# First complete version of the gated conformer, pooling and FFN block as one hand-synchronised five-engine program with split float32r matmuls

A Trainium2 kernel in raw Bass, reviewed for correctness before it was run.

## The reference

~~~python
import jax, jax.numpy as jnp
from jax import lax
import numpy as np
D_MODEL = 1024
BATCH = 1
SEQ = 1024
DEPTH = 1
CONV_DIM = D_MODEL
CONV_KERNEL = 31
POOL_DIM = D_MODEL
POOL_WINDOWS = (2, 4, 8, 16)
N_POOL_GROUPS = len(POOL_WINDOWS)
POOL_GROUP_DIM = POOL_DIM // N_POOL_GROUPS
POOL_OUT_GROUP_DIM = D_MODEL // N_POOL_GROUPS
D_FF = 2816
FFN_KERNEL = 3
IN_COLS = 2 * CONV_DIM + POOL_DIM + 2 * D_MODEL
EPS = 1e-6
kernel_name = "hybrid_gated_conformer_pool_block"
def rmsnorm(x, g):
    xf = x.astype(jnp.float32)
    y = xf * lax.rsqrt(jnp.mean(xf * xf, axis=-1, keepdims=True) + EPS)
    return (y * g.astype(jnp.float32)).astype(x.dtype)
def layernorm(x, g, b):
    xf = x.astype(jnp.float32)
    mu = jnp.mean(xf, axis=-1, keepdims=True)
    var = jnp.mean(jnp.square(xf - mu), axis=-1, keepdims=True)
    y = (xf - mu) * lax.rsqrt(var + EPS)
    return (y * g.astype(jnp.float32) + b.astype(jnp.float32)).astype(x.dtype)
def causal_dwconv(x, w, b):
    k, c = w.shape
    xp = jnp.pad(x, ((0, 0), (k - 1, 0), (0, 0)))
    y = lax.conv_general_dilated(
        xp, w[:, None, :].astype(x.dtype), window_strides=(1,), padding="VALID",
        dimension_numbers=("NWC", "WIO", "NWC"), feature_group_count=c)
    return y + b
def conformer_conv_branch(val, gate, dw_w, dw_b, ln_g, ln_b, w_out):
    u = val * jax.nn.sigmoid(gate)
    u = causal_dwconv(u, dw_w, dw_b)
    u = layernorm(u, ln_g, ln_b)
    u = jax.nn.silu(u)
    return jnp.einsum("bsc,cd->bsd", u, w_out)
def pool_branch(u, w_groups, scale):
    b, s, _ = u.shape
    uf = u.astype(jnp.float32).reshape(b, s, N_POOL_GROUPS, POOL_GROUP_DIM)
    cs = jnp.cumsum(uf, axis=1)
    pos1 = jnp.arange(1, s + 1, dtype=jnp.float32)[None, :, None]
    outs = []
    for g, w in enumerate(POOL_WINDOWS):
        c = cs[:, :, g]
        lag = jnp.pad(c[:, : s - w], ((0, 0), (w, 0), (0, 0)))
        cnt = jnp.minimum(pos1, float(w))
        outs.append((c - lag) / cnt - uf[:, :, g])
    pooled = jnp.stack(outs, axis=2).astype(u.dtype)
    y = jnp.einsum("bsgc,gcd->bsgd", pooled, w_groups).reshape(b, s, D_MODEL)
    return y * scale
def gdfn(h, w_up, dw_w, dw_b, w_down):
    u = jnp.einsum("bsd,df->bsf", h, w_up)
    u = causal_dwconv(u, dw_w, dw_b)
    a, g = jnp.split(u, 2, axis=-1)
    return jnp.einsum("bsf,fd->bsd", jax.nn.gelu(a) * g, w_down)
def setup_inputs(seed: int = 0) -> dict:
    key = jax.random.key(seed)
    ks = jax.random.split(key, 20)
    f32 = jnp.float32
    nrm = lambda k, shape: jax.random.normal(k, shape, f32)
    L, D = DEPTH, D_MODEL
    return {
        "x": nrm(ks[0], (BATCH, SEQ, D)),
        "w_in": nrm(ks[1], (L, D, IN_COLS)) * D ** -0.5,
        "b_in": nrm(ks[2], (L, IN_COLS)) * 0.02,
        "conv_dw_w": nrm(ks[3], (L, CONV_KERNEL, CONV_DIM)) * CONV_KERNEL ** -0.5,
        "conv_dw_b": nrm(ks[4], (L, CONV_DIM)) * 0.02,
        "conv_ln_g": 1.0 + 0.05 * nrm(ks[5], (L, CONV_DIM)),
        "conv_ln_b": 0.02 * nrm(ks[6], (L, CONV_DIM)),
        "conv_w_out": nrm(ks[7], (L, CONV_DIM, D)) * CONV_DIM ** -0.5,
        "pool_w": nrm(ks[8], (L, N_POOL_GROUPS, POOL_GROUP_DIM, POOL_OUT_GROUP_DIM)) * POOL_GROUP_DIM ** -0.5,
        "pool_scale": 1.0 + 0.05 * nrm(ks[9], (L, D)),
        "mix_w_out": nrm(ks[10], (L, D, D)) * D ** -0.5,
        "norm_mix": 1.0 + 0.05 * nrm(ks[11], (L, D)),
        "ffn_w_up": nrm(ks[12], (L, D, 2 * D_FF)) * D ** -0.5,
        "ffn_dw_w": nrm(ks[13], (L, FFN_KERNEL, 2 * D_FF)) * FFN_KERNEL ** -0.5,
        "ffn_dw_b": nrm(ks[14], (L, 2 * D_FF)) * 0.02,
        "ffn_w_down": nrm(ks[15], (L, D_FF, D)) * D_FF ** -0.5,
        "norm_ffn": 1.0 + 0.05 * nrm(ks[16], (L, D)),
        "norm_final": 1.0 + 0.05 * nrm(ks[17], (D,)),
    }
def reference(x, w_in, b_in, conv_dw_w, conv_dw_b, conv_ln_g, conv_ln_b, conv_w_out,
              pool_w, pool_scale, mix_w_out, norm_mix, ffn_w_up, ffn_dw_w, ffn_dw_b,
              ffn_w_down, norm_ffn, norm_final):
    c0 = CONV_DIM
    c1 = 2 * CONV_DIM
    c2 = c1 + POOL_DIM
    c3 = c2 + D_MODEL
    for l in range(DEPTH):
        h = rmsnorm(x, norm_mix[l])
        proj = jnp.einsum("bsd,dc->bsc", h, w_in[l]) + b_in[l]
        conv_val, conv_gate = proj[..., :c0], proj[..., c0:c1]
        pool_in = proj[..., c1:c2]
        gate_a = jax.nn.sigmoid(proj[..., c2:c3])
        gate_b = jax.nn.sigmoid(proj[..., c3:])
        ya = conformer_conv_branch(conv_val, conv_gate, conv_dw_w[l], conv_dw_b[l],
                                   conv_ln_g[l], conv_ln_b[l], conv_w_out[l])
        yb = pool_branch(pool_in, pool_w[l], pool_scale[l])
        merged = gate_a * ya + gate_b * yb
        x = x + jnp.einsum("bsd,de->bse", merged, mix_w_out[l])
        h = rmsnorm(x, norm_ffn[l])
        x = x + gdfn(h, ffn_w_up[l], ffn_dw_w[l], ffn_dw_b[l], ffn_w_down[l])
    return rmsnorm(x, norm_final)
_drawn_inputs = setup_inputs
def setup_inputs(seed=0):
    import zlib
    import numpy as np
    out = dict(_drawn_inputs(seed))
    spreads = {}
    factors = {'b_in': 6.445,
     'conv_dw_b': 4.413,
     'conv_ln_g': 2.858,
     'conv_ln_b': 8.0,
     'ffn_dw_b': 4.066,
     'pool_scale': 3.492,
     'norm_ffn': 2.711}
    for name, (base, spread) in spreads.items():
        noise = np.random.default_rng([zlib.crc32(name.encode()), seed]).standard_normal(out[name].shape)
        drawn = base * np.exp(spread * noise) if base else spread * noise
        out[name] = __import__('jax').numpy.asarray(drawn.astype(out[name].dtype))
    for name, factor in factors.items():
        out[name] = (out[name] * factor).astype(out[name].dtype)
    return out
~~~

## The kernel

A first version; none has passed the check yet.

The kernel keeps the whole 1024 by 1024 activation on chip with channels on partitions. It streams 122 weight chunks through two raw buffers, and GpSimd splits each into a rounded high part and a low remainder. Every large product is then three float32r matmuls, which approach fp32 accuracy. Norm statistics come from ones-matmuls, the depthwise convolutions run as shifted multiply-adds on VectorE, and each FFN down projection is interleaved with the next up projection. All ordering is by explicit counting semaphores, and `cv`/`cv_r` and `ga`/`ga_r` are two dtypes of the same bytes.

~~~python
EPS = 1e-6
P = 128
SEQ = 1024
HALF = SEQ // 2
DM = 1024
KT = DM // P
TAPS = 31
PAD = TAPS - 1
WINDOWS = (2, 4, 8, 16)
NG = len(WINDOWS)
WPAD = max(WINDOWS)
D_FF = 2816
FT = D_FF // P
CH = 8 * P
CHUNK_PAIRS = 2
STEPS = FT // CHUNK_PAIRS
_cols = {}
_n = 0
for _name, _w in (("b_in", 5 * KT), ("conv_w", KT * TAPS), ("conv_b", KT), ("ln_g", KT), ("ln_b", KT),
                  ("scale", KT), ("norm_mix", KT), ("norm_ffn", KT), ("norm_final", KT),
                  ("ffn_w", 2 * FT * 3), ("ffn_b", 2 * FT), ("edge", NG * WPAD)):
    _cols[_name] = _n
    _n += _w
NPAR = _n
N_POOL = 0
N_CONV = N_POOL + KT
N_GATE_A = N_CONV + 3 * KT
N_OUT = N_GATE_A + KT
N_MIX = N_OUT + KT
N_FFN = N_MIX + KT
UPC = 2 * CHUNK_PAIRS
DNC = 2
NCHUNKS = N_FFN + STEPS * (UPC + DNC)
def build(nc, xT, wstream, pool_w, params, outT):
    import concourse.bass as bass
    from concourse import mybir
    from contextlib import ExitStack
    f32, f32r = mybir.dt.float32, mybir.dt.float32r
    ACT = mybir.ActivationFunctionType
    ALU = mybir.AluOpType
    ctx = ExitStack()
    with ctx:
        def sb(name, cols, dt=f32):
            return ctx.enter_context(nc.sbuf_tensor(name, [P, cols], dt))
        def two_views(name_f32, name_f32r, cols):
            with nc.sbuf_tensor(name_f32, [P, cols], f32) as plain:
                pass
            return plain, sb(name_f32r, cols, f32r)
        def sem(name):
            return ctx.enter_context(nc.semaphore(name))
        TS = KT * SEQ
        h_hi, h_lo = sb("h_hi", TS, f32r), sb("h_lo", TS, f32r)
        res = sb("res", TS)
        cv, cv_r = two_views("cv", "cv_r", TS)
        ga, ga_r = two_views("ga", "ga_r", TS)
        raw = sb("raw", 2 * CH)
        w_hi, w_lo = sb("w_hi", 2 * CH, f32r), sb("w_lo", 2 * CH, f32r)
        tmp = sb("tmp", 4 * SEQ)
        par = sb("par", NPAR)
        ones = sb("ones", P)
        ident = sb("ident", P)
        small = sb("small", 64)
        ps = ctx.enter_context(nc.psum_tensor("ps", [P, 4 * SEQ], f32))
        def slot(n, a=0, b=SEQ):
            return ps[:, n * SEQ + a:n * SEQ + b]
        def tile(t, i, a=0, b=SEQ):
            return t[:, bass.ds(i * SEQ + a, b - a)]
        def par1(name, i):
            return par[:, bass.ds(i + _cols[name], 1)]
        GL = tmp[:, 0:PAD + SEQ]
        csum = tmp[:, PAD + SEQ:PAD + 2 * SEQ]
        ln_sq = [tmp[:, 0:SEQ], tmp[:, 2080:2080 + SEQ]]
        ln_diag = csum
        nsq = [tmp[:, i * HALF:(i + 1) * HALF] for i in range(2)]
        nt = [tmp[:, (2 + i) * HALF:(3 + i) * HALF] for i in range(2)]
        ndiag = tmp[:, 4 * HALF:5 * HALF]
        acc_a = [tmp[:, i * SEQ:(i + 1) * SEQ] for i in range(2)]
        acc_b = [tmp[:, (2 + i) * SEQ:(3 + i) * SEQ] for i in range(2)]
        XW = WPAD + SEQ
        px = [cv[:, i * XW:(i + 1) * XW] for i in range(2)]
        pst = [cv[:, (2 + i) * XW:(3 + i) * XW] for i in range(2)]
        pw_raw = cv[:, 4 * XW:4 * XW + 2 * CH]
        pp_hi = [ga_r[:, i * SEQ:(i + 1) * SEQ] for i in range(2)]
        pp_lo = [ga_r[:, (2 + i) * SEQ:(3 + i) * SEQ] for i in range(2)]
        pw_hi, pw_lo = ga_r[:, 4 * SEQ:6 * SEQ], ga_r[:, 6 * SEQ:8 * SEQ]
        par_loaded, pw_loaded, xre_loaded, out_stored = (sem(n) for n in ("par_loaded", "pw_loaded", "xre_loaded", "out_stored"))
        x_loaded = [sem(f"x_loaded{h}") for h in range(2)]
        raw_loaded = [sem(f"raw_loaded{s}") for s in range(2)]
        split_go, w_hi_done, w_split, w_used = sem("split_go"), sem("w_hi_done"), sem("w_split"), sem("w_used")
        consts = sem("consts")
        names = ("sq", "sqmm", "ss", "std", "rinv", "diag", "bc", "val", "hi", "lo")
        norm_sem = {(tag, h): {n: sem(f"{tag}{h}_{n}") for n in names}
                    for tag in ("n1", "n2", "nf") for h in range(2)}
        pw_hi_done, pw_lo_done = sem("pw_hi_done"), sem("pw_lo_done")
        p_in, p_dve, p_hi, p_lo, pool_mm, yb_done = (sem(n) for n in ("p_in", "p_dve", "p_hi", "p_lo", "pool_mm", "yb_done"))
        sig_gate, sig_gb, glu_done, conv_step, cv_done, cs_done, gb_done = (
            sem(n) for n in ("sig_gate", "sig_gb", "glu_done", "conv_step", "cv_done", "cs_done", "gb_done"))
        pads = sem("pads")
        sa_done = sem("sa_done")
        ln_mean, ln_d, ln_sqd, ln_sqmm, ln_ss, ln_std, ln_rinv, ln_dg, ln_bc, ln_n, ln_z, z_hi, z_lo = (
            sem(n) for n in ("ln_mean", "ln_d", "ln_sqd", "ln_sqmm", "ln_ss", "ln_std", "ln_rinv", "ln_dg",
                             "ln_bc", "ln_n", "ln_z", "z_hi", "z_lo"))
        co_a, co_m, co_hi, co_lo = (sem(n) for n in ("co_a", "co_m", "co_hi", "co_lo"))
        x1_done = sem("x1_done")
        f_acca, f_accb, f_ca1, f_ca, f_cb1, f_cb, f_gelu, f_g, f_hi, f_lo, dn_mm, dn_ev = (
            sem(n) for n in ("f_acca", "f_accb", "f_ca1", "f_ca", "f_cb1", "f_cb", "f_gelu", "f_g", "f_hi", "f_lo", "dn_mm", "dn_ev"))
        block = ctx.enter_context(nc.Block())
        def wait(eng, s, v):
            if not (isinstance(v, int) and v <= 0):
                eng.wait_ge(s, v)
        @block.sync
        def _(sp):
            sp.dma_start(par[:, :], params).then_inc(par_loaded, 16)
            for h in range(2):
                sp.dma_start(res[:, :].rearrange("p (k n) -> p k n", k=KT)[:, :, h * HALF:(h + 1) * HALF],
                             xT.rearrange("(k p) n -> p k n", p=P)[:, :, h * HALF:(h + 1) * HALF]).then_inc(x_loaded[h], 16)
                if h == 0:
                    for s in range(2):
                        sp.dma_start(raw[:, s * CH:(s + 1) * CH], wstream[s * P:(s + 1) * P, :]).then_inc(raw_loaded[s], 16)
            sp.dma_start(pw_raw, pool_w).then_inc(pw_loaded, 16)
            with sp.Fori(1, NCHUNKS // 2) as i:
                for s in range(2):
                    sp.wait_ge(w_split, 2 * i + s - 1)
                    sp.dma_start(raw[:, s * CH:(s + 1) * CH],
                                 wstream[bass.ds((2 * i + s) * P, P), :]).then_inc(raw_loaded[s], 16)
            for h in range(2):
                for q in range(2):
                    sp.wait_ge(norm_sem["nf", h]["val"], 4 * (q + 1))
                    sp.dma_start(
                        outT.rearrange("(k p) n -> p k n", p=P)[:, 4 * q:4 * q + 4, h * HALF:(h + 1) * HALF],
                        res[:, :].rearrange("p (k n) -> p k n", k=KT)[:, 4 * q:4 * q + 4, h * HALF:(h + 1) * HALF],
                    ).then_inc(out_stored, 16)
            sp.wait_ge(out_stored, 64)
        @block.gpsimd
        def _(pool):
            pool.memset(ones[:, :], 1.0).then_inc(consts, 1)
            pool.memset(small[:, 60:61], EPS).then_inc(consts, 1)
            pool.memset(ident[:, :], 0.0).then_inc(consts, 1)
            pool.wait_ge(consts, 3)
            pool.affine_select(out=ident[:, :], in_=ident[:, :], compare_op=ALU.not_equal, fill=1.0,
                               base=0, pattern=[[-1, P]], channel_multiplier=1).then_inc(consts, 1)
            def split(n, s, i):
                pool.wait_ge(raw_loaded[s], 16 * (i + 1))
                wait(pool, w_used, n - 1)
                pool.sem_inc(split_go, 1)
                r, hi, lo = (t[:, s * CH:(s + 1) * CH] for t in (raw, w_hi, w_lo))
                pool.tensor_copy(hi, r).then_inc(w_hi_done, 1)
                pool.wait_ge(w_hi_done, n + 1)
                pool.tensor_tensor(lo, r, hi.bitcast(f32), ALU.subtract).then_inc(w_split, 1)
            for s in range(2):
                split(s, s, 0)
            with pool.Fori(1, NCHUNKS // 2) as i:
                for s in range(2):
                    split(2 * i + s, s, i)
        @block.scalar
        def _(act):
            eps = small[:, 60:61]
            def norm(tag, h, ready, ready_val, split):
                z = norm_sem[tag, h]
                for k in range(KT):
                    act.wait_ge(ready, ready_val(k))
                    if k >= 2:
                        act.wait_ge(z["sqmm"], k - 1)
                    act.activation(nsq[k % 2], tile(res, k, h * HALF, (h + 1) * HALF), ACT.Square).then_inc(z["sq"], 1)
                act.wait_ge(z["ss"], 1)
                act.activation(small[:, 8 * h:8 * h + 4], slot(2 + h, 0, 4), ACT.Sqrt, bias=eps, scale=1.0 / DM).then_inc(z["std"], 1)
            def norm_hi(tag, h):
                z = norm_sem[tag, h]
                for k in range(KT):
                    act.wait_ge(z["val"], k + 1)
                    act.activation(tile(h_hi, k, h * HALF, (h + 1) * HALF), nt[k % 2], ACT.Copy).then_inc(z["hi"], 1)
            act.wait_ge(consts, 4)
            norm("n1", 0, x_loaded[0], lambda k: 16, True)
            act.wait_ge(par_loaded, 16)
            norm_hi("n1", 0)
            norm("n1", 1, x_loaded[1], lambda k: 16, True)
            norm_hi("n1", 1)
            act.wait_ge(pw_loaded, 16)
            act.activation(pw_hi, pw_raw, ACT.Copy).then_inc(pw_hi_done, 1)
            def pool_in(g):
                for j in range(2):
                    act.wait_ge(w_used, N_POOL + 2 * g + j + 1)
                    wait(act, p_lo, 2 * g)
                    act.activation(px[j][:, WPAD:], slot(j), ACT.Identity, bias=par1("b_in", 2 * KT + 2 * g + j)).then_inc(p_in, 1)
            def pool_hi(g):
                for j in range(2):
                    act.wait_ge(p_dve, 2 * g + j + 1)
                    wait(act, pool_mm, 2 * g)
                    act.activation(pp_hi[j], px[j][:, WPAD:], ACT.Copy).then_inc(p_hi, 1)
            def pool_out(g):
                for m in range(2):
                    act.wait_ge(pool_mm, 2 * g + m + 1)
                    act.activation(tile(res, 2 * g + m), slot(2 + m), ACT.Copy, scale=par1("scale", 2 * g + m)).then_inc(yb_done, 1)
            pool_in(0)
            pool_hi(0)
            with act.Fori(1, NG) as g:
                pool_in(g)
                pool_out(g - 1)
                pool_hi(g)
            def gates(c, first=False):
                act.wait_ge(w_used, N_CONV + 3 * c + 2)
                if first:
                    act.wait_ge(p_lo, 2 * NG)
                act.activation(tile(cv, c), slot(1), ACT.Sigmoid, bias=par1("b_in", KT + c)).then_inc(sig_gate, 1)
                if first:
                    pool_out(NG - 1)
                act.wait_ge(w_used, N_CONV + 3 * c + 3)
                act.activation(slot(2), slot(2), ACT.Sigmoid, bias=par1("b_in", 4 * KT + c)).then_inc(sig_gb, 1)
            gates(0, True)
            with act.Fori(1, KT) as c:
                gates(c)
            def gate_a(i):
                for j in range(2):
                    act.wait_ge(w_used, N_GATE_A + 2 * i + j + 1)
                    act.activation(tile(ga, 2 * i + j), slot(j), ACT.Sigmoid, bias=par1("b_in", 3 * KT + 2 * i + j)).then_inc(sa_done, 1)
            act.wait_ge(pool_mm, 2 * NG)
            with act.Fori(0, KT // 2 - 1) as i:
                gate_a(i)
            for c in range(KT):
                act.wait_ge(ln_d, c + 1)
                if c >= 2:
                    act.wait_ge(ln_sqmm, c - 1)
                act.activation(ln_sq[c % 2], tile(cv, c), ACT.Square).then_inc(ln_sqd, 1)
            gate_a(KT // 2 - 1)
            act.wait_ge(ln_ss, 1)
            act.activation(small[:, 16:16 + KT], slot(3, 0, KT), ACT.Sqrt, bias=eps, scale=1.0 / DM).then_inc(ln_std, 1)
            with act.Fori(0, KT) as c:
                act.wait_ge(ln_n, c + 1)
                act.activation(tile(cv, c), tile(cv, c), ACT.Silu, bias=par1("ln_b", c), scale=par1("ln_g", c)).then_inc(ln_z, 1)
                act.wait_ge(w_used, N_OUT)
                act.wait_ge(ln_z, c + 1)
                act.activation(tile(h_hi, c), tile(cv, c), ACT.Copy).then_inc(z_hi, 1)
            act.wait_ge(z_lo, KT)
            xr = xT.rearrange("(k p) n -> p k n", p=P)
            with act.Fori(0, KT // 2) as i:
                for j in range(2):
                    act.wait_ge(co_m, 2 * i + j + 1)
                    act.activation(tile(cv_r, 2 * i + j), tile(res, 2 * i + j), ACT.Copy).then_inc(co_hi, 1)
                act.wait_ge(co_lo, 2 * i + 2)
                act.dma_start(res[:, bass.ds(2 * i * SEQ, 2 * SEQ)].rearrange("p (k n) -> p k n", k=2),
                              xr[:, bass.ds(2 * i, 2), :]).then_inc(xre_loaded, 16)
            for h in range(2):
                norm("n2", h, x1_done, lambda k: k + 1, True)
                norm_hi("n2", h)
            def up(p, s, gs, n, dn_need):
                act.wait_ge(w_used, n + 1)
                wait(act, f_g, p - 1)
                act.activation(acc_a[s], slot(2 * s), ACT.Identity, bias=par1("ffn_b", p), scale=par1("ffn_w", p * 3 + 2)).then_inc(f_acca, 1)
                act.wait_ge(f_ca, p + 1)
                act.activation(acc_a[s], acc_a[s], ACT.Gelu_apprx_tanh).then_inc(f_gelu, 1)
                act.wait_ge(w_used, n + 2)
                wait(act, f_lo, p - 1)
                act.activation(acc_b[s], slot(2 * s + 1), ACT.Identity, bias=par1("ffn_b", p + FT), scale=par1("ffn_w", (p + FT) * 3 + 2)).then_inc(f_accb, 1)
                act.wait_ge(f_g, p + 1)
                if dn_need is not None:
                    act.wait_ge(w_used, dn_need)
                act.activation(tile(cv_r, gs), acc_b[s], ACT.Copy).then_inc(f_hi, 1)
            up(0, 0, 0, N_FFN, None)
            up(1, 1, 1, N_FFN + 2, None)
            def ffn(i):
                n = N_FFN + UPC + 12 * i
                for s in range(2):
                    up(4 * i + 2 + s, s, 2 + s, n + 2 * s, None if isinstance(i, int) else n)
                for s in range(2):
                    up(4 * i + 4 + s, s, s, n + 6 + 2 * s, n + 6)
            ffn(0)
            with act.Fori(1, STEPS // 2) as i:
                ffn(i)
            for h in range(2):
                norm("nf", h, dn_ev, lambda k: 8 * (STEPS - 1) + k + 1, False)
        @block.vector
        def _(dve):
            def norm_stat(tag, h):
                z = norm_sem[tag, h]
                dve.wait_ge(z["std"], 1)
                dve.reciprocal(small[:, 8 * h + 4:8 * h + 8], small[:, 8 * h:8 * h + 4]).then_inc(z["rinv"], 1)
                dve.wait_ge(z["rinv"], 1)
                if h:
                    dve.wait_ge(norm_sem[tag, 0]["bc"], 1)
                for j in range(4):
                    dve.tensor_scalar(ndiag[:, j * P:(j + 1) * P], ident[:, :], small[:, 8 * h + 4 + j:8 * h + 5 + j], None,
                                      ALU.mult).then_inc(z["diag"], 1)
            def norm(tag, h, gain):
                z = norm_sem[tag, h]
                norm_stat(tag, h)
                dve.wait_ge(z["bc"], 1)
                r = (h * HALF, (h + 1) * HALF)
                for k in range(KT):
                    if k >= 2:
                        dve.wait_ge(z["lo"], k - 1)
                    dve.scalar_tensor_tensor(out=nt[k % 2], in0=tile(res, k, *r), scalar=par1(gain, k),
                                             in1=slot(2 + h, HALF, SEQ), op0=ALU.mult, op1=ALU.mult).then_inc(z["val"], 1)
                    if k:
                        low(tag, h, k - 1)
                low(tag, h, KT - 1)
            def low(tag, h, k):
                z = norm_sem[tag, h]
                r = (h * HALF, (h + 1) * HALF)
                dve.wait_ge(z["hi"], k + 1)
                dve.tensor_tensor(tile(h_lo, k, *r), nt[k % 2], tile(h_hi, k, *r).bitcast(f32), ALU.subtract).then_inc(z["lo"], 1)
            dve.wait_ge(consts, 4)
            dve.wait_ge(par_loaded, 16)
            for h in range(2):
                if h:
                    dve.wait_ge(norm_sem["n1", 0]["lo"], KT)
                norm("n1", h, "norm_mix")
            dve.wait_ge(norm_sem["n1", 1]["lo"], KT)
            for t in px + pst:
                dve.memset(t[:, 0:WPAD], 0.0).then_inc(pads, 1)
            dve.memset(GL[:, 0:PAD], 0.0).then_inc(pads, 1)
            dve.memset(csum, 0.0).then_inc(pads, 1)
            dve.wait_ge(pw_hi_done, 1)
            dve.tensor_tensor(pw_lo, pw_raw, pw_hi.bitcast(f32), ALU.subtract).then_inc(pw_lo_done, 1)
            dve.wait_ge(pads, 6)
            sums = [0]
            def added(ins):
                sums[0] += 1
                ins.then_inc(pads, 1)
                dve.wait_ge(pads, 6 + sums[0])
            for g, w in enumerate(WINDOWS):
                for j in range(2):
                    dve.wait_ge(p_in, 2 * g + j + 1)
                    src, d, n = px[j], 1, 0
                    while d < w:
                        added(dve.tensor_tensor(pst[n][:, WPAD:], src[:, WPAD:], src[:, WPAD - d:WPAD - d + SEQ], ALU.add))
                        src, d, n = pst[n], 2 * d, 1 - n
                    e = _cols["edge"] + g * WPAD
                    added(dve.tensor_tensor(src[:, WPAD:2 * WPAD], src[:, WPAD:2 * WPAD], par[:, e:e + WPAD], ALU.mult))
                    dve.scalar_tensor_tensor(out=px[j][:, WPAD:], in0=src[:, WPAD:], scalar=1.0 / w, in1=px[j][:, WPAD:],
                                             op0=ALU.mult, op1=ALU.subtract).then_inc(p_dve, 1)
                    dve.wait_ge(p_dve, 2 * g + j + 1)
                for j in range(2):
                    dve.wait_ge(p_hi, 2 * g + j + 1)
                    if g:
                        dve.wait_ge(pool_mm, 2 * g)
                    dve.tensor_tensor(pp_lo[j], px[j][:, WPAD:], pp_hi[j].bitcast(f32), ALU.subtract).then_inc(p_lo, 1)
            def conv(c, first=False):
                dve.wait_ge(sig_gate, c + 1)
                wait(dve, cs_done, c)
                dve.scalar_tensor_tensor(out=GL[:, PAD:], in0=slot(0), scalar=par1("b_in", c), in1=tile(cv, c),
                                         op0=ALU.add, op1=ALU.mult).then_inc(glu_done, 1)
                dve.wait_ge(glu_done, c + 1)
                if first:
                    dve.wait_ge(yb_done, 2 * NG)
                step = 30 * c
                dve.tensor_scalar(slot(3), GL[:, PAD:], par1("conv_w", c * TAPS + PAD), par1("conv_b", c),
                                  ALU.mult, ALU.add).then_inc(conv_step, 1)
                for t in range(PAD - 1):
                    dve.wait_ge(conv_step, step + t + 1)
                    dve.scalar_tensor_tensor(out=slot(3), in0=GL[:, t:t + SEQ], scalar=par1("conv_w", c * TAPS + t),
                                             in1=slot(3), op0=ALU.mult, op1=ALU.add).then_inc(conv_step, 1)
                    if t == 16:
                        dve.wait_ge(sig_gb, c + 1)
                        dve.tensor_tensor(tile(res, c), slot(2), tile(res, c), ALU.mult).then_inc(gb_done, 1)
                dve.wait_ge(conv_step, step + PAD)
                dve.scalar_tensor_tensor(out=tile(cv, c), in0=GL[:, PAD - 1:PAD - 1 + SEQ], scalar=par1("conv_w", c * TAPS + PAD - 1),
                                         in1=slot(3), op0=ALU.mult, op1=ALU.add).then_inc(cv_done, 1)
                dve.wait_ge(cv_done, c + 1)
                dve.tensor_tensor(csum, csum, tile(cv, c), ALU.add).then_inc(cs_done, 1)
            conv(0, True)
            with dve.Fori(1, KT) as c:
                conv(c)
            dve.wait_ge(ln_mean, 1)
            with dve.Fori(0, KT) as c:
                dve.scalar_tensor_tensor(out=tile(cv, c), in0=slot(2), scalar=-1.0 / DM, in1=tile(cv, c),
                                         op0=ALU.mult, op1=ALU.add).then_inc(ln_d, 1)
            dve.wait_ge(ln_std, 1)
            dve.reciprocal(small[:, 24:24 + KT], small[:, 16:16 + KT]).then_inc(ln_rinv, 1)
            dve.wait_ge(ln_rinv, 1)
            for j in range(KT):
                dve.tensor_scalar(ln_diag[:, j * P:(j + 1) * P], ident[:, :], small[:, 24 + j:25 + j], None, ALU.mult).then_inc(ln_dg, 1)
            dve.wait_ge(ln_bc, 1)
            dve.wait_ge(ln_d, KT)
            with dve.Fori(0, KT) as c:
                dve.tensor_tensor(tile(cv, c), slot(2), tile(cv, c), ALU.mult).then_inc(ln_n, 1)
            with dve.Fori(0, KT) as c:
                dve.wait_ge(z_hi, c + 1)
                dve.tensor_tensor(tile(h_lo, c), tile(cv, c), tile(h_hi, c).bitcast(f32), ALU.subtract).then_inc(z_lo, 1)
            dve.wait_ge(sa_done, KT)
            dve.wait_ge(gb_done, KT)
            with dve.Fori(0, KT // 2) as i:
                for j in range(2):
                    m = 2 * i + j
                    dve.wait_ge(w_used, N_OUT + m + 1)
                    dve.tensor_tensor(tile(ga, m), slot(j), tile(ga, m), ALU.mult).then_inc(co_a, 1)
                    dve.wait_ge(co_a, m + 1)
                    dve.tensor_tensor(tile(res, m), tile(ga, m), tile(res, m), ALU.add).then_inc(co_m, 1)
                    dve.wait_ge(co_hi, m + 1)
                    dve.tensor_tensor(tile(ga_r, m), tile(res, m), tile(cv_r, m).bitcast(f32), ALU.subtract).then_inc(co_lo, 1)
            dve.wait_ge(xre_loaded, 16 * (KT // 2))
            with dve.Fori(0, KT // 2) as i:
                for j in range(2):
                    dve.wait_ge(w_used, N_MIX + 2 * i + j + 1)
                    dve.tensor_tensor(tile(res, 2 * i + j), slot(j), tile(res, 2 * i + j), ALU.add).then_inc(x1_done, 1)
            dve.wait_ge(x1_done, KT)
            for h in range(2):
                if h:
                    dve.wait_ge(norm_sem["n2", 0]["lo"], KT)
                norm("n2", h, "norm_ffn")
            def up(p, s, gs):
                for f, acc, started, first_tap, done, n in ((p, acc_a[s], f_acca, f_ca1, f_ca, 2 * s),
                                                            (p + FT, acc_b[s], f_accb, f_cb1, f_cb, 2 * s + 1)):
                    dve.wait_ge(started, p + 1)
                    for d, s_done in ((1, first_tap), (2, done)):
                        dve.scalar_tensor_tensor(out=acc[:, d:], in0=slot(n, 0, SEQ - d), scalar=par1("ffn_w", f * 3 + 2 - d),
                                                 in1=acc[:, d:], op0=ALU.mult, op1=ALU.add).then_inc(s_done, 1)
                        if d == 1:
                            dve.wait_ge(s_done, p + 1)
                dve.wait_ge(f_gelu, p + 1)
                dve.wait_ge(f_cb, p + 1)
                dve.tensor_tensor(acc_b[s], acc_a[s], acc_b[s], ALU.mult).then_inc(f_g, 1)
                dve.wait_ge(f_hi, p + 1)
                dve.tensor_tensor(tile(ga_r, gs), acc_b[s], tile(cv_r, gs).bitcast(f32), ALU.subtract).then_inc(f_lo, 1)
            def down(q, n):
                for m in range(KT):
                    if m % 4 == 3:
                        dve.wait_ge(w_used, n + m // 4 + 1)
                    else:
                        dve.wait_ge(dn_mm, 6 * q + m - m // 4 + 1)
                    wait(dve, dn_ev, 8 * q + m)
                    dve.tensor_tensor(tile(res, m), slot(m % 4), tile(res, m), ALU.add).then_inc(dn_ev, 1)
            dve.wait_ge(norm_sem["n2", 1]["lo"], KT)
            for s in range(2):
                up(s, s, s)
            def ffn(i):
                n = N_FFN + UPC + 12 * i
                for s in range(2):
                    up(4 * i + 2 + s, s, 2 + s)
                down(2 * i, n + 4)
                for s in range(2):
                    up(4 * i + 4 + s, s, s)
                down(2 * i + 1, n + 10)
            ffn(0)
            with dve.Fori(1, STEPS // 2) as i:
                ffn(i)
            down(STEPS - 1, NCHUNKS - 2)
            dve.wait_ge(dn_ev, 8 * STEPS)
            for h in range(2):
                z = norm_sem["nf", h]
                norm_stat("nf", h)
                dve.wait_ge(z["bc"], 1)
                for k in range(KT):
                    t = tile(res, k, h * HALF, (h + 1) * HALF)
                    dve.scalar_tensor_tensor(out=t, in0=t, scalar=par1("norm_final", k), in1=slot(2 + h, HALF, SEQ),
                                             op0=ALU.mult, op1=ALU.mult).then_inc(z["val"], 1)
        @block.tensor
        def _(pe):
            def three(out, a_hi, a_lo, b_hi, b_lo, start, stop):
                nc.tensor.matmul(out, a_hi, b_lo, start=start, stop=False)
                nc.tensor.matmul(out, a_lo, b_hi, start=False, stop=False)
                return nc.tensor.matmul(out, a_hi, b_hi, start=False, stop=stop)
            def project(n, s, dst, mov_hi, mov_lo, half_ready=None):
                pe.wait_ge(w_split, n + 1)
                for h in range(2):
                    if half_ready:
                        pe.wait_ge(half_ready[h], KT)
                    for k in range(KT):
                        c = s * CH + k * P
                        last = three(slot(dst, h * HALF, (h + 1) * HALF), w_hi[:, c:c + P], w_lo[:, c:c + P],
                                     tile(mov_hi, k, h * HALF, (h + 1) * HALF), tile(mov_lo, k, h * HALF, (h + 1) * HALF),
                                     k == 0, k == KT - 1)
                last.then_inc(w_used, 1)
            def norm(tag, h):
                z = norm_sem[tag, h]
                for k in range(KT):
                    pe.wait_ge(z["sq"], k + 1)
                    for j in range(4):
                        last = nc.tensor.matmul(slot(2 + h, j, j + 1), nsq[k % 2][:, j * P:(j + 1) * P], ones[:, 0:1],
                                                start=(k == 0 and j == 0), stop=(k == KT - 1), skip_group_check=True)
                    last.then_inc(z["sqmm"] if k < KT - 1 else z["ss"], 1)
                pe.wait_ge(z["diag"], 4)
                nc.tensor.matmul(slot(2 + h, HALF, SEQ), ones[:, :], ndiag, start=True, stop=True).then_inc(z["bc"], 1)
            pe.wait_ge(consts, 4)
            for h in range(2):
                norm("n1", h)
            n1_ready = [norm_sem["n1", h]["lo"] for h in range(2)]
            def pool_project(g):
                for j in range(2):
                    wait(pe, p_in, 2 * g)
                    project(N_POOL + 2 * g + j, j, j, h_hi, h_lo, n1_ready)
            def pool_map(g, gw):
                pe.wait_ge(p_lo, 2 * (g + 1))
                wait(pe, yb_done, 2 * g)
                for m in range(2):
                    for h in range(2):
                        for k in range(2):
                            last = three(slot(2 + m, h * HALF, (h + 1) * HALF), gw(pw_hi, k, m), gw(pw_lo, k, m),
                                         pp_hi[k][:, h * HALF:(h + 1) * HALF], pp_lo[k][:, h * HALF:(h + 1) * HALF],
                                         k == 0, k == 1)
                    last.then_inc(pool_mm, 1)
            def static_w(g):
                return lambda t, k, m: t[:, g * 4 * P + (2 * k + m) * P:g * 4 * P + (2 * k + m + 1) * P]
            pool_project(0)
            pe.wait_ge(pw_lo_done, 1)
            for g in range(1, NG):
                pool_project(g)
                pool_map(g - 1, static_w(g - 1))
            def conv_project(c, s, between=None):
                wait(pe, glu_done, c)
                project(N_CONV + 3 * c, s, 0, h_hi, h_lo)
                wait(pe, sig_gate, c)
                project(N_CONV + 3 * c + 1, 1 - s, 1, h_hi, h_lo)
                if between:
                    between()
                wait(pe, gb_done, c)
                project(N_CONV + 3 * c + 2, s, 2, h_hi, h_lo)
            def last_group():
                pool_map(NG - 1, static_w(NG - 1))
                pe.wait_ge(yb_done, 2 * NG)
            pe.wait_ge(p_in, 2 * NG)
            conv_project(0, 0, last_group)
            conv_project(1, 1)
            with pe.Fori(1, KT // 2) as i:
                for j in range(2):
                    conv_project(2 * i + j, j)
            pe.wait_ge(glu_done, KT)
            pe.wait_ge(sig_gate, KT)
            def gate_a(i, first=False):
                for j in range(2):
                    if not first:
                        wait(pe, sa_done, 2 * i + j - 1)
                    project(N_GATE_A + 2 * i + j, j, j, h_hi, h_lo)
            gate_a(0, True)
            with pe.Fori(1, KT // 2 - 1) as i:
                gate_a(i)
            pe.wait_ge(cs_done, KT)
            pe.wait_ge(gb_done, KT)
            for h in range(2):
                last = nc.tensor.matmul(slot(2, h * HALF, (h + 1) * HALF), ones[:, :], csum[:, h * HALF:(h + 1) * HALF],
                                        start=True, stop=True)
            last.then_inc(ln_mean, 1)
            gate_a(KT // 2 - 1)
            for c in range(KT):
                pe.wait_ge(ln_sqd, c + 1)
                for j in range(KT):
                    last = nc.tensor.matmul(slot(3, j, j + 1), ln_sq[c % 2][:, j * P:(j + 1) * P], ones[:, 0:1],
                                            start=(c == 0 and j == 0), stop=(c == KT - 1), skip_group_check=True)
                last.then_inc(ln_sqmm if c < KT - 1 else ln_ss, 1)
            pe.wait_ge(ln_dg, KT)
            for h in range(2):
                last = nc.tensor.matmul(slot(2, h * HALF, (h + 1) * HALF), ones[:, :], ln_diag[:, h * HALF:(h + 1) * HALF],
                                        start=True, stop=True)
            last.then_inc(ln_bc, 1)
            pe.wait_ge(z_lo, KT)
            pe.wait_ge(sa_done, KT)
            def out_project(i, first=False):
                for j in range(2):
                    if not first:
                        wait(pe, co_a, 2 * i + j - 1)
                    project(N_OUT + 2 * i + j, j, j, h_hi, h_lo)
            out_project(0, True)
            with pe.Fori(1, KT // 2) as i:
                out_project(i)
            pe.wait_ge(co_lo, KT)
            def mix_project(i, first=False):
                for j in range(2):
                    if not first:
                        wait(pe, x1_done, 2 * i + j - 1)
                    project(N_MIX + 2 * i + j, j, j, cv_r, ga_r)
            mix_project(0, True)
            with pe.Fori(1, KT // 2) as i:
                mix_project(i)
            for h in range(2):
                norm("n2", h)
            n2_ready = [norm_sem["n2", h]["lo"] for h in range(2)]
            def up(p, s, n, dn):
                wait(pe, f_cb, p - 1)
                for j in range(2):
                    if dn is not None:
                        pe.wait_ge(dn_ev, dn + 2 * s + j)
                    project(n + j, j, 2 * s + j, h_hi, h_lo, n2_ready if dn is None else None)
            def down(q, n, gs):
                pe.wait_ge(f_lo, 2 * q + 2)
                for m in range(KT):
                    if m % 4 == 0:
                        pe.wait_ge(w_split, n + m // 4 + 1)
                    if m < 4:
                        pe.wait_ge(f_cb, 2 * q + 3 + m // 2)
                    else:
                        pe.wait_ge(dn_ev, 8 * q + m - 3)
                    for h in range(2):
                        for k in range(2):
                            c = (m // 4) * CH + ((m % 4) * 2 + k) * P
                            last = three(slot(m % 4, h * HALF, (h + 1) * HALF), w_hi[:, c:c + P], w_lo[:, c:c + P],
                                         tile(cv_r, gs + k, h * HALF, (h + 1) * HALF), tile(ga_r, gs + k, h * HALF, (h + 1) * HALF),
                                         k == 0, k == 1)
                    last.then_inc(w_used if m % 4 == 3 else dn_mm, 1)
            for s in range(2):
                up(s, s, N_FFN + 2 * s, None)
            def ffn(i):
                n = N_FFN + UPC + 12 * i
                for s in range(2):
                    up(4 * i + 2 + s, s, n + 2 * s, None if isinstance(i, int) else 16 * i - 3)
                down(2 * i, n + 4, 0)
                for s in range(2):
                    up(4 * i + 4 + s, s, n + 6 + 2 * s, 16 * i + 5)
                down(2 * i + 1, n + 10, 2)
            ffn(0)
            with pe.Fori(1, STEPS // 2) as i:
                ffn(i)
            q, n = STEPS - 1, NCHUNKS - 2
            pe.wait_ge(f_lo, 2 * q + 2)
            for m in range(KT):
                if m % 4 == 0:
                    pe.wait_ge(w_split, n + m // 4 + 1)
                pe.wait_ge(dn_ev, 8 * q + m - 3)
                for h in range(2):
                    for k in range(2):
                        c = (m // 4) * CH + ((m % 4) * 2 + k) * P
                        last = three(slot(m % 4, h * HALF, (h + 1) * HALF), w_hi[:, c:c + P], w_lo[:, c:c + P],
                                     tile(cv_r, k, h * HALF, (h + 1) * HALF), tile(ga_r, k, h * HALF, (h + 1) * HALF),
                                     k == 0, k == 1)
                last.then_inc(w_used if m % 4 == 3 else dn_mm, 1)
            pe.wait_ge(dn_ev, 8 * STEPS)
            for h in range(2):
                norm("nf", h)
def lay_out(np, x, w_in, b_in, conv_dw_w, conv_dw_b, conv_ln_g, conv_ln_b, conv_w_out, pool_w, pool_scale,
            mix_w_out, norm_mix, ffn_w_up, ffn_dw_w, ffn_dw_b, ffn_w_down, norm_ffn, norm_final):
    def block_tiles(w):
        k, n = w.shape
        return w.reshape(k // P, P, n // P, P).transpose(2, 1, 0, 3).reshape(n // P, P, k)
    a, b, c, ga, gb = (block_tiles(w_in[0][:, i * DM:(i + 1) * DM]) for i in range(5))
    chunks = list(c)
    for t in range(KT):
        chunks += [a[t], b[t], gb[t]]
    chunks += list(ga) + list(block_tiles(conv_w_out[0])) + list(block_tiles(mix_w_out[0]))
    up = block_tiles(ffn_w_up[0])
    dn = ffn_w_down[0].reshape(STEPS, CHUNK_PAIRS, P, 2, 4, P).transpose(0, 3, 2, 4, 1, 5).reshape(STEPS, 2, P, CH)
    def ups(q):
        return [t for p in range(CHUNK_PAIRS * q, CHUNK_PAIRS * (q + 1)) for t in (up[p], up[p + FT])]
    chunks += ups(0)
    for q in range(1, STEPS):
        chunks += ups(q) + list(dn[q - 1])
    chunks += list(dn[STEPS - 1])
    stream = np.ascontiguousarray(np.concatenate(chunks, axis=0))
    def per_channel(v):
        return v.reshape(-1, P).T
    edge = np.zeros((NG, WPAD), np.float32)
    for g, w in enumerate(WINDOWS):
        edge[g] = w / np.minimum(np.arange(1, WPAD + 1), w)
    params = np.ascontiguousarray(np.concatenate([
        per_channel(b_in[0]),
        conv_dw_w[0].reshape(TAPS, KT, P).transpose(2, 1, 0).reshape(P, KT * TAPS),
        per_channel(conv_dw_b[0]), per_channel(conv_ln_g[0]), per_channel(conv_ln_b[0]), per_channel(pool_scale[0]),
        per_channel(norm_mix[0]), per_channel(norm_ffn[0]), per_channel(norm_final),
        ffn_dw_w[0].reshape(3, 2 * FT, P).transpose(2, 1, 0).reshape(P, 2 * FT * 3),
        per_channel(ffn_dw_b[0]), np.broadcast_to(edge.reshape(1, -1), (P, NG * WPAD)),
    ], axis=1))
    pw = np.ascontiguousarray(pool_w[0].reshape(NG, 2, P, 2, P).transpose(2, 0, 1, 3, 4).reshape(P, 2 * CH))
    return {"xT": np.ascontiguousarray(x[0].T), "wstream": stream, "pool_w": pw, "params": params}
def kernel(**inputs):
    import numpy as np
    import concourse.bacc as bacc
    from concourse import mybir
    from concourse.bass_utils import run_bass_kernel_spmd
    arrays = lay_out(np, **{k: np.asarray(v) for k, v in inputs.items()})
    nc = bacc.Bacc("TRN2", target_bir_lowering=False, num_devices=1)
    args = [nc.dram_tensor(f"in_{n}", arrays[n].shape, mybir.dt.float32, kind="ExternalInput").ap()
            for n in ("xT", "wstream", "pool_w", "params")]
    out = nc.dram_tensor("outT", (DM, SEQ), mybir.dt.float32, kind="ExternalOutput").ap()
    build(nc, *args, out)
    r = run_bass_kernel_spmd(nc, [{f"in_{n}": a for n, a in arrays.items()}], core_ids=[0])
    return np.ascontiguousarray(r.results[0]["outT"].T)[None]
~~~

## The check

The check is the build for the chip, then a run in the instruction-level simulator with its race detector on. The run must end, and the outputs must be finite and agree with the reference within bounds. The ways it can end:

A. it passes
B. a data race: two accesses to the same memory (SBUF, PSUM or DRAM) that nothing orders, a PSUM bank conflict among them
C. a semaphore race: a wait that different increments can meet, or an increment or clear that is not ordered with a wait and can change what the wait sees
D. deadlock or hang: instructions wait on each other for ever, whether the build finds the cycle, the simulator stops, or the run times out
E. NaN or inf turns up in an output or on the way
F. wrong values: finite, but they differ from the reference by more than the check allows
G. a read of memory that was never written or still holds another tile's data, or an access out of bounds
H. the build refuses the kernel: no space, an operand or instruction that the hardware rules do not allow, or a check of the builder such as low-precision accumulation
I. the chip stops the program with an error

## The review, before the run

**Space.** Six and a quarter 32 KiB regions plus `tmp` make 200 KiB. `par` (584 columns), `ones`, `ident` and `small` add 3616 bytes, so the total is 208416 bytes per partition. The Trainium skill's SBUF page leaves about 208 KiB (212992 bytes), so it fits if `two_views` really reuses the freed address. PSUM is exactly eight banks, and each half of a slot is one bank.

**Weight stream.** Chunk n goes to slot n%2.
- The raw reload waits `w_split >= 2*i+s-1`, so chunk n-2 is already split and each `raw_loaded[s]` has one DMA in flight.
- The split waits `w_used >= n-1`, so chunk n-2 has been consumed.
- The conv base 8+3c alternates parity, and `conv_project(c, s)` uses s, 1-s, s. All other bases are even.
- The count is 56 + 4 + 5·12 + 2 = 122, matching `lay_out`.

**Pool phase.** `px` is rewritten after `p_lo >= 2g`, `pp_hi` after `pool_mm >= 2g`, and slots 2 and 3 after `yb_done >= 2g`. The pads are zeroed and `pads` is waited on. Window sums alternate `pst[0]` and `pst[1]`, with every step waited through `added`. `edge` corrects the first 16 positions.

**Conv.** One `tensor_scalar` plus 29 taps gives 30 `conv_step` increments, matching `step = 30 * c`. Tap 29 writes `cv`, so all 31 taps are used. Slot 0 is freed by `glu_done`, slot 1 by `sig_gate` and slot 2 by `gb_done`. Slot 3 is taken only after `yb_done >= 8`. `last_group` cannot deadlock, because ACT runs `pool_out(NG-1)` before it waits for the third chunk.

**Layernorm.** `ln_sq` avoids `csum` (columns 1054 to 2078). `ln_diag` overwrites `csum` only after `ln_mean`. `h_hi` is reused after `w_used >= N_OUT`.

**Sums.** In `norm`, only k=0, j=0 carries `start`. By the skill's PSUM page this clears the bank's bits, so columns 1 to 3 overwrite first and then accumulate.

**Mix.** The reload of `res` waits `co_lo >= 2i+2`, which follows both readers. VectorE waits for all 64 of `xre_loaded`.

**FFN counts.**
- For the first ups of trip i, slot k was last used by row 4+k of down(2i-1). It is free at 8(2i-1)+5+k = 16i-3+k, which is the code's `16 * i - 3` plus `2*s+j`. The second pair needs 16i+5, as written.
- In `down`, slots 0 and 1 need `f_cb >= 2q+3` and slots 2 and 3 need 2q+4. Rows 4 to 7 need `8*q+m-3`. All match.
- `dn_mm` gives six increments per q, and `6*q+m-m//4+1` maps rows 0,1,2,4,5,6 to 1..6.
- `cv_r[gs]` is reused after `w_used >= n` or `n+6`, when the earlier down is finished.
- VectorE's b half waits `f_accb`, which ACT issues after `f_ca`, so `f_cb` also covers the a half.

**Final norm.** PE waits `dn_ev >= 88`. ACT starts at 81+k and stalls on `sqmm` without a cycle. Stores wait `val` at 4 and 8, and then `out_stored` at 64.

**Same-engine hazards.** VectorE and ScalarE read-after-write steps wait on their own semaphores: `rinv`, `glu_done`, `cv_done`, `co_a`, `ln_z`, `f_ca1`, `f_cb1`.

**Layout and numerics.** The projection order a, b, c, ga, gb agrees with the `b_in` offsets. The `dn` transpose gives column (m%4)·256+k·128, as PE reads it. `Gelu_apprx_tanh` matches the default gelu. Dropping only lo·lo leaves a small error.

**Least trusted.** The builder has the most room to object: `two_views` uses handles after release, about 120 semaphores are claimed, and `par1` feeds register-addressed [P,1] scalars inside loops. `split_go` is incremented but never awaited, which is harmless.

Chances: A 68, B 7, C 3, D 4, E 2, F 5, G 2, H 8, I 1.

Forecast: A

## The result

The version passed the check.

## Why

The run shows only that the check is satisfied: the build, a run that ends, the race detector, and finite values within the bounds. No earlier try and no run with a part left out is shown. The orderings below come from reading the code, and each slip named is not run.

**Weight buffers.** Next to GpSimd's wait on `raw_loaded`, these waits close the ring.
- SP reloads `raw` only after `sp.wait_ge(w_split, 2 * i + s - 1)`. For chunk n = 2i+s this means that chunk n-2 is split.
- GpSimd overwrites `w_hi` only after `wait(pool, w_used, n - 1)`, so PE has finished chunk n-2.
- PE waits `w_split` at n+1, and the low part itself follows `w_hi_done`.

A bound one smaller in the GpSimd wait would let the copy race with matmuls that still read the same half.

**Chunk parity.** `conv_project` takes three chunks per tile, so it passes s, 1-s, s and alternates s with c. A fixed s would make PE read the other half from the one just split.

**Last pool group.** PE runs `last_group` between the second and third chunk of conv tile 0. ACT runs `pool_out(NG - 1)` after the first sigmoid and before it waits for the third chunk. VectorE waits `yb_done` at 8 before its first write to slot 3. If ACT waited for the third chunk first, PE would stand in `pe.wait_ge(yb_done, 2 * NG)`, ahead of that chunk, and neither could move.

**FFN slots.** Down step q has rows 0 to 7, and row r is evacuated when `dn_ev` reaches 8q+r+1.
- Slot k was last used by row 4+k. For q = 2i-1 that gives 16i-3+k, which is `16 * i - 3` plus `2 * s + j`. For q = 2i it gives 16i+5+k.
- The last down step waits `8 * q + m - 3`. With q = 10 that is 77+m, which for rows 0 to 3 is the evacuation of row 4+m of step 9 and for rows 4 to 7 that of row m-4 of step 10.
- A base one lower would let PE write a bank that VectorE still reads.

**Operand tiles.** `cv_r` tiles 0 and 1 are rewritten after `w_used` reaches n+6, once chunks n+4 and n+5 are consumed. Tiles 2 and 3 are rewritten after n. The `ga_r` write follows `f_hi`, so the same wait covers it.

**Residual.** `res` holds the pool result, then the merged value, then x again. The reload waits `act.wait_ge(co_lo, 2 * i + 2)`, after ACT's copy and VectorE's subtraction have both read those tiles. VectorE waits for the whole total of 64 before it adds, so the four DMAs on one semaphore cannot satisfy it early.

**Shared addresses.** `two_views` needs the second tensor to take the address just released. No value is written through one view and read through the other, so dtype reinterpretation carries no data. If `cv_r` landed elsewhere, `cv` would overlap a later tensor or the space would not suffice.

**Statistics columns.** `start=(k == 0 and j == 0)` clears the bank's written-bits once. Columns 1 to 3 then overwrite on first touch and accumulate afterwards. A `start` on every column's first matmul would clear the bits of the columns already written in that bank, and the next tile would overwrite their sums.

**Numbers.** Each split product keeps hi·lo, lo·hi and hi·hi. The pass shows that the error is within the bounds but not by how much. It does not show whether one matmul per product would also have passed.

## On a chip

The Trainium skill's page "ScalarE: Activation LUTs" says that functions such as exp and sqrt are cubic tables with a fitted error; the margin that `Sqrt`, `Sigmoid`, `Silu` and `Gelu_apprx_tanh` leave is stated by nothing shown. How a chip rounds float32r operands, on which the split rests, is stated by nothing shown. No timing was shown either.

## The review in hindsight

The forecast was right. The deciding step was to turn the FFN waits into numbers: "It is free at 8(2i-1)+5+k = 16i-3+k, which is the code's `16 * i - 3` plus `2*s+j`". With that, the ring bounds and the order around `last_group`, the hazards with the most moving parts were closed by lines of code.

One statement is wrong. "Six and a quarter 32 KiB regions plus `tmp` make 200 KiB" counts `tmp` twice. Five large tensors make 160 KiB, `raw`, `w_hi` and `w_lo` make 24, and `tmp` makes 16. The total of 200 KiB is right, so the conclusion stands.

The review gave its least trust to the builder: reused handles, semaphore count and scalars at loop-dependent addresses. The declarations come to exactly 120 semaphores, against 256 on the overview page, so that doubt could have been narrowed by counting; how many are reserved is not shown. For `two_views`, the review could have noted that `cv` and `cv_r` never pass a value between them. That reduces the question to whether the builder takes a released handle and where the allocator puts the second tensor, neither of which the listing shows.

## What to carry to other kernels

In a hand-synchronised pipeline that shares PSUM slots between two phases, write the evacuation count of each slot's last user as a formula in the loop index and compare it with the wait, including the peeled first and last trips. Where several DMAs in flight together share one semaphore, wait for their whole total before using any of the data. Where several columns of one PSUM bank accumulate side by side, let only the first matmul into that bank carry the start flag, and check that its output covers every 32-partition quadrant that the later ones write.
